# A change to a kernel

A Trainium2 kernel in raw Bass. Each change is traced through the code before it is run; then its result is given, and at the end why.

## The inputs

From the reference program:

~~~python
D_MODEL = 1024
BATCH = 1
SEQ = 256
DEPTH = 2
GRID_W = 64
CTX_LEN = 256
N_MIXERS = 3
N_LAYERS_A = (DEPTH + 2) // N_MIXERS
N_LAYERS_B = (DEPTH + 1) // N_MIXERS
N_LAYERS_C = DEPTH // N_MIXERS
N_MOD = 6
HEAD_DIM = 64
N_HEADS = D_MODEL // (2 * HEAD_DIM)
V_HEAD_DIM = 2 * HEAD_DIM
Q_BLOCK = 128
ROPE_THETA = 10000.0
D_FF = 4 * D_MODEL
HYENA_EMB_DIM = 33
HYENA_FILTER_ORDER = 64
HYENA_SHORT_WIDTH = 3
HYENA_DECAY_TARGET = 1e-2
HYENA_FAST_DECAY_PCT = 0.3
HYENA_SLOW_DECAY_PCT = 1.5
CONV_WIDTH = 31
NORM_EPS = 1e-6
LN_EPS = 1e-5
DEPTH_2 = 1
MIX = D_MODEL // 2
GM_CHUNK = 128
GM_GROUPS = 4
GM_GW = MIX // GM_GROUPS
CONV_WIDTH_2 = 4
LRU_BLOCKS = 8
LRU_BW = MIX // LRU_BLOCKS
LRU_C = 8.0
N_HEADS_2 = 8
HEAD_DIM_2 = MIX // N_HEADS_2
N_KV = 2
HPG = N_HEADS_2 // N_KV
CMP_LEN = 32
CMP_STRIDE = 16
SLC_LEN = 64
SLC_TOPN = 8
WIN = 512
NSA_Q = N_HEADS_2 * HEAD_DIM_2
NSA_KV = N_KV * HEAD_DIM_2
POOL_WINDOWS = (2, 4, 8, 16)
POOL_GROUPS = len(POOL_WINDOWS)
EPS = 1e-6
def setup_inputs(seed=0):
    out = dict(first_inputs(seed))
    for name, value in second_inputs(seed + 1).items():
        if name != "x":
            out[name + "_2"] = value
    return out
def setup_inputs(seed=0):
    import zlib
    import numpy as np
    out = dict(_drawn_inputs(seed))
    spreads = {}
    factors = {'hy_b_short': 2.827,
     'hy_b_out': 29.431,
     'gm_norm_g_2': 32.541,
     'gm_b_2': 27.744,
     'lru_ba_2': 64.0,
     'lru_bx_2': 51.35,
     'cmp_pe_2': 59.614,
     'pool_scale_2': 22.033,
     'router_b_group_2': 56.104,
     'router_b_expert_2': 42.949,
     'final_norm_g_2': 8.366,
     'attn_subln': 3.244,
     'hy_b_in': 4.776,
     'conv_b_2': 6.045,
     'lru_wa_2': 3.603,
     'norm2_g_2': 8.0}
    for name, (base, spread) in spreads.items():
        noise = np.random.default_rng([zlib.crc32(name.encode()), seed]).standard_normal(out[name].shape)
        drawn = base * np.exp(spread * noise) if base else spread * noise
        out[name] = jnp.asarray(drawn.astype(out[name].dtype))
    for name, factor in factors.items():
        out[name] = (out[name] * factor).astype(out[name].dtype)
    return out
~~~

## The kernel

This version passes the check below. Parts that the changes do not touch are left out, as marked.

~~~python
from contextlib import ExitStack
import math
import numpy as np
import concourse.bass as bass
from concourse import mybir
F32 = mybir.dt.float32
F32R = mybir.dt.float32r
ACT = mybir.ActivationFunctionType
ALU = mybir.AluOpType
AX = mybir.AxisListType.X
P = 128
D = 1024
KT = D // P
T = 256
# ... lines 15 to 17 left out
RING = 3
CW = 2048
# ... lines 20 to 34 left out
EPS = 1e-6
MASKED = -1e30
BRANCH_ORDER = (0, 3, 1, 2)
POOL_WINDOWS = (2, 4, 8, 16)
U0, V0, GATE0, REC0, Q0, KV0, NSAG0, XD0, MG0 = 0, 512, 1024, 1536, 2048, 2560, 3328, 3352, 3864
ATT_MODS = 8
# ... lines 41 to 48 stand in the diff
        return tuple(range(a, a + n))
    def mat(name, lead, c0):
        return (name, lead, 0, D, cols(c0, 256))
    def down(name, lead, c0):
        return (name, lead, 0, MIX, cols(c0, 512))
    def mlp(layer):
        return [mat("w_mlp_in", (layer,), 256 * j) for j in range(16)] + \
            [("w_mlp_out", (layer,), D * g, D, cols(256 * m, 256)) for m in range(4) for g in range(4)]
    out = [mat("attn_w_qkv", (0,), c0 + 256 * j) for c0 in (0, D, 2 * D) for j in range(4)]
    out += [mat("attn_w_out", (0,), 256 * j) for j in range(4)]
    out += mlp(0)
    out += [mat("hy_w_in", (0,), c0 + 256 * j) for c0 in (2 * D, D, 0) for j in range(4)]
# ... lines 61 to 64 left out
    for c in [kv(0) + kv(1), kv(2) + kv(4), qcol(0) + qcol(1), qcol(2) + qcol(3), kv(3) + kv(5), cols(NSAG0, 24)]:
        out.append(("w_in_2", (0,), 0, D, c))
    for c0 in (REC0, REC0 + 256, GATE0, GATE0 + 256, XD0, XD0 + 256, V0, V0 + 256, U0, U0 + 256):
        out.append(mat("w_in_2", (0,), c0))
    for n in BRANCH_ORDER:
        out += [mat("w_in_2", (0,), MG0 + D * n + 256 * j) for j in range(4)]
# ... lines 71 to 77 left out
    after = {w: 1 for w in range(4, 12)}
# ... lines 79 to 83 left out
    for w, entry in enumerate(out):
        at.append(len(stream))
        stream.append(entry)
        for _ in range(after.get(w, 0)):
            layer, tile = divmod(2 * len(mods) + START_TILES, 48)
            mods.append(len(stream))
            stream.append(mat("w_mod", (layer,), P * tile))
    assert 2 * len(mods) + START_TILES == 96
# ... lines 92 to 223 left out
def program(nc, A, out):
# ... lines 225 to 227 left out
    def s(name):
        if name not in sems:
            sems[name] = stack.enter_context(nc.semaphore(name))
        return sems[name]
# ... lines 232 to 246 left out
    def nth(tag, step, count):
        before = 0
        for t, n in turns_of[step]:
            if t == tag:
                return s(step), before + count
            before += n
        raise KeyError((tag, step))
# ... lines 254 to 295 left out
    class Chain:
        def __init__(self, eng, name):
            self.eng, self.sem, self.count, self.n, self.step = eng, s(name), 0, None, 0
        def tick(self, ins):
            self.count += 1
            ins.then_inc(self.sem, 1)
            return up(self.count, self.n, self.step)
        def __call__(self, ins):
            self.eng.wait_ge(self.sem, self.tick(ins))
# ... lines 305 to 309 left out
    with stack:
        def alloc(where, name, shape, dt=F32):
            return where.enter_context(nc.sbuf_tensor(name, [P, *shape], dt))
        raw = alloc(stack, "raw", [RING, CW])
# ... lines 314 to 320 left out
        uhi = alloc(stack, "uhi", [KT, T], F32R)
# ... lines 322 to 326 left out
        std = alloc(stack, "std", [T])
        rstd = alloc(stack, "rstd", [T])
# ... lines 329 to 332 left out
        small = alloc(stack, "small", [64])
        cvec = alloc(stack, "cvec", [KT, 2])
        csil = alloc(stack, "csil", [KT, 2])
        hdn = alloc(stack, "hdn", [T])
        zero = alloc(stack, "zero", [1], F32R)
        own_head = alloc(stack, "own_head", [HEADS], F32R)
        ps = stack.enter_context(nc.psum_tensor("ps", [P, 8, 512], F32))
        with ExitStack() as st:
# ... lines 341 to 343 left out
            with ExitStack() as st2:
# ... lines 345 to 348 left out
                ctx = alloc(st2, "ctx", [KT, T])
# ... lines 350 to 355 left out
        with ExitStack() as st:
            mstart = alloc(st, "mstart", [START_TILES // 2, CW])
# ... lines 358 to 402 left out
        with ExitStack() as st:
# ... lines 404 to 429 left out
            with ExitStack() as st2:
                utok_hi = alloc(st2, "utok_hi", [TT, D], F32R)
                utok_lo = alloc(st2, "utok_lo", [TT, D], F32R)
# ... lines 433 to 443 left out
        def ccol(name):
            c0, n = CONST[name]
            return con[:, c0:c0 + n]
        ones, ident, rot = ccol("ones"), ccol("ident"), ccol("rot")
# ... lines 448 to 456 left out
            return gm[:, 0, 0, :] if tag == "mix_in" else carry[:]
        def in_bank(layer, g):
            return (2, 0, 3)[g] if layer else g
        def mod_scale(layer, part, who):
            return modv[:, layer * 48 + part * 8:layer * 48 + part * 8 + 8, who]
# ... lines 462 to 467 stand in the diff
        tapf, tapb = sq[:, 0:4, :].rearrange("p (t a) c -> p t (a c)", t=TT), sq[:, 4:8, :].rearrange("p (t a) c -> p t (a c)", t=TT)
        poolw = macc[:].rearrange("p a c -> p (a c)")[:, 0:MT * P].rearrange("p (m c) -> p m c", m=MT)
        vc, cpe = hdn[:, 0:P], hdn[:, P:P + 2 * CMP_LEN].rearrange("p (c l) -> p c l", c=2)
        def hi_at(i):
            return whi[:, split_slot(i), :]
# ... lines 473 to 477 left out
        def raw_at(i):
            return raw[:, raw_slot(i), :] if raw_slot(i) < RING else ((raw_more[:, 0, :], raw_more[:, 1, :]) if i < I_HY else (flat(y[:]), spare[:], flat(xslots[:])[:, CW:2 * CW], raw_late[:, 0, :], raw_late[:, 1, :]))[raw_slot(i) - RING]
# ... lines 480 to 484 left out
        pair_x = ((uhi, ulo), (xhi, xlo))
# ... lines 486 to 503 left out
        slot_of = {n: MT * b for b, n in enumerate(BRANCH_ORDER)}
# ... lines 505 to 507 left out
        PAIR = {t: p for p, t in enumerate((9, 10, 11, 12, 13, 14, 15, 18, 19, 20))}
        block = stack.enter_context(nc.Block())
        @block.sync
        def _(sp):
            W = A["weights"]
            for dst, src in [(cvec[:], A["cvec"]), (con[:], A["const"]), (par[:], A["params"]),
                             (lamv, A["attn_lambda"].partition_broadcast(P))]:
# ... lines 515 to 525 stand in the diff
                    for j in range(RING):
                        sp.wait_ge(s("lo_ready"), n * RING + (first + j - RING + 1))
                        sp.dma_start(raw[:, (first + j) % RING, :], W[bass.ds(n * RING + (first + j), 1)].rearrange("a p c -> (a p) c"))\
                            .then_inc(s(f"raw_loaded{(first + j) % RING}"), 16)
                for i in range(last - rest, last):
                    sp.wait_ge(s("lo_ready"), i - RING + 1)
                    sp.dma_start(raw[:, i % RING, :], W[i]).then_inc(s(f"raw_loaded{i % RING}"), 16)
            load_in_turns(RING, I_MLP0)
            for i in range(I_MLP0, I_HY + RING):
                sp.wait_ge(s("lo_ready"), raw_before(i) + 1)
                sp.dma_start(raw_at(i), W[i]).then_inc(s(f"raw_loaded{raw_slot(i)}"), 16)
            load_in_turns(I_HY + RING, expert_at(1))
            sp.wait_ge(*routed("dve", "experts_known"))
            for x in range(1, EXPERTS):
                at = x - 1 if x < DENSE else DENSE - 1 + ORDER[x - DENSE]
                chunk = sp.value_load(first_chunk[0:1, at:at + 1], min_val=I_MOE, max_val=expert_at(EXPERTS - 1))
                for c in range(6):
                    i = expert_at(x) + c
                    if i == expert_at(DENSE):
                        sp.wait_ge(*routed("pe", "inputs_turned", 3))
                    elif i == expert_at(DENSE) + 4:
                        sp.wait_ge(s("moe_weighted"), 2 * DENSE)
                    elif i == MORE_SLOTS[5]:
                        sp.wait_ge(s("chunk_used"), expert_at(DENSE - 1) + 4)
                    elif i in (MORE_SLOTS[6], MORE_SLOTS[7]):
                        sp.wait_ge(s("gathered"), 4 * BATCHES)
                    else:
                        before = raw_before(i) if i > expert_at(DENSE) else i - RING
                        if before >= expert_at(DENSE) and is_small((before - expert_at(DENSE)) // 6):
                            sp.wait_ge(s("chunk_used"), before + 1)
                        else:
                            sp.wait_ge(s("lo_ready"), split_order(before) + 1)
                    sp.dma_start(raw_at(i), W[bass.ds(chunk + c, 1)].rearrange("a p c -> (a p) c")).then_inc(s(f"raw_loaded{raw_slot(i)}"), 16)
            for c, part in cuts("final", "normed"):
                sp.wait_ge(*nth("final", "normed", c + 1))
                sp.dma_start(out[:, part, :], y[:, part, :]).then_inc(s("stored"), 16)
            sp.wait_ge(s("stored"), 16 * len(cuts("final", "normed")))
        @block.gpsimd
        def _(pool):
            pool.wait_ge(s("chunk_used"), I_HY)
            for dst, src in [(fwo[0:HD, :], A["hy_filt_w_out"][:, 0:D]), (fwo[HD:P, :], A["hy_filt_w_out"][:, D:2 * D]), (dft[:], A["dft"]), (idft[:], A["idft"])]:
                pool.dma_start(dst, src).then_inc(s("hyena_loaded"), 16)
            pool.wait_ge(s("chunk_used"), I_PROJ)
            for dst, src in [(cpe, A["cmp_pe"]), (conb[:], A["const_b"]), (gmw[:], A["gm_ws"]),
                             (gmb[:].rearrange("p a b -> p (a b)"), A["gm_b"].partition_broadcast(P)), (poolw, A["pool_w"])]:
                pool.dma_start(dst, src).then_inc(s("mixer_loaded"), 16)
            pool.wait_ge(*nth("mlp1", "sumsq", 1))
            for dst, src in [(w1c[:], A["cmp_w1"]), (w2c[:], A["cmp_w2"])]:
# ... lines 574 to 578 left out
            for w, name in enumerate(("lru_wa", "lru_wx")):
                for o in range(2):
                    pool.dma_start(lruw[o * HD:(o + 1) * HD, w, :, o * HD:(o + 1) * HD], A[name][o]).then_inc(s("lru_loaded"), 16)
            pool.wait_ge(*nth("merged", "normed", 4))
            for dst, src in [(wr[:], A["router_w"]), (rb[:], A["router_b"].partition_broadcast(P)), (order4[:], A["order4"])]:
                pool.dma_start(dst, src).then_inc(s("router_loaded"), 16)
            pool.dma_start(conm[:], A["const_m"]).then_inc(s("router_loaded"), 16)
        @block.tensor
        def _(pe):
# ... lines 588 to 596 left out
            def idle_work(bank, n):
                for _ in range(n):
                    mm(ps[:, bank, 0:T], ones, ccol("cos"), start=True, stop=True)
# ... lines 600 to 603 left out
            def tiles(i, bank_of, xs, kts=8, width=2, cols=T, k0=0, first=True, last=True, x_wait=None, between=None, half_done=None):
# ... lines 605 to 625 left out
            def by_parts(step, tag, k):
                for c, part in cuts(tag, step):
                    if part.start == k:
                        pe.wait_ge(*nth(tag, step, c + 1))
# ... lines 630 to 662 left out
            def modulation(i, q, n=None, step=0, turn=0):
                pe.wait_ge(s("mod_drained"), up(q + 1, n, turn))
                weights_ready(i, n, step)
                for m in range(2):
                    ins = mm(ps[:, 7, m:m + 1], macc[:, i % RING, m * P:(m + 1) * P], ones[:, 0:1], start=True, stop=True)
                used(ins)
            def modulation_column(i, j):
# ... lines 670 to 672 left out
                for m in range(2):
                    ins = mm(ps[:, 7, 2 * j + m:2 * j + m + 1], macc[:, i % RING, m * P:(m + 1) * P], ones[:, 0:1], start=True, stop=True)
                used(ins)
            def modulation_rows(i, q):
                pe.wait_ge(s("mod_drained"), q)
                pe.wait_ge(s(f"raw_loaded{raw_slot(i)}"), 16 * raw_loads(i))
                for k in range(KT):
                    c = 32 * (k % 4)
                    mm(ps[c:c + 32, 7, 256:512], csil_wide[:, k, :], raw_at(i)[:, k * 256:(k + 1) * 256], start=k < 4, stop=k >= 4, tile_position=(0, c))
            def rows_summed(i):
                weights_ready(i)
                for m in range(2):
                    ins = mm(ps[:, 7, m:m + 1], macc[:, i % RING, m * P:(m + 1) * P], small[:, 28:29], start=True, stop=True)
                used(ins)
            def sum_part(tag, bank, c, src=sq):
                _, part = cuts(tag, "squares")[c]
                pe.wait_ge(*nth(tag, "squares", c + 1))
                if tag in CARRIED and c == 0:
                    mm(ps[:, bank, 0:T], ones, carry_of(tag), start=True, stop=False)
                for k in range(part.start, part.stop):
                    ins = mm(ps[:, bank, 0:T], ones, src[:, k, :], start=k == 0 and tag not in CARRIED, stop=k == KT - 1)
                if part.stop == KT:
                    ins.then_inc(s("sumsq"), 1)
            def sum_squares(tag, bank, src=sq):
                for c, _ in cuts(tag, "squares"):
                    sum_part(tag, bank, c, src)
            def filter_layer(j):
# ... lines 700 to 702 left out
                else:
                    pe.wait_ge(s("filter_sin"), j)
                    w, x = fw2[0:HD, j - 1, :], hdn[0:HD, :]
# ... lines 706 to 708 left out
            def filter_taps(half, t0):
# ... lines 710 to 716 left out
                for d in range(2):
                    a = slice(d * HD, (d + 1) * HD)
                    ins = mm(ps[:, b + d, :], hdn[a, t0 * P:(t0 + 1) * P], fwo[a, half * 512:half * 512 + 512], start=True, stop=True)
                ins.then_inc(s("filter_taps"), 1)
            def filter_spec(half, kind):
                pe.wait_ge(s("taps_ready"), 2 * half + 2)
                b = SPEC_BANK[half, kind]
                for k in range(2):
                    for t0 in range(TT):
                        ins = mm(ps[:, b + k, :], dft[:, t0, (2 * kind + k) * P:(2 * kind + k + 1) * P],
                                 (tapf if kind else taps)[:, t0, :], start=t0 == 0, stop=t0 == 1)
# ... lines 728 to 763 stand in the diff
                if of_mlp:
                    mm(ps[:, bank, 0:T], ones, carry[:], start=True, stop=False)
                for k in range(2):
                    mm(ps[:, bank, 0:T], ones, sq[:, k, :], start=k == 0 and not of_mlp, stop=False)
                pe.wait_ge(*nth(tag, "squares", 4))
                for k in (6, 7):
                    ins = mm(ps[:, bank, 0:T], ones, sq[:, k, :], start=False, stop=k == KT - 1)
                ins.then_inc(s("sumsq"), 1)
            lat, con_x = (uhi, ulo), (ctx_hi, ctx_lo)
# ... lines 773 to 778 left out
            for i, g, q in items(I_QKV, I_ATT):
# ... lines 780 to 785 left out
                weights_ready(i)
                if g < 4:
                    ins = tiles(i, lambda m, _: ps[:, b, m * T:(m + 1) * T], [lat]) if g else stage_first(i, b, "x")
                elif g < 8:
                    ins = tiles(i, lambda m, x_i: ps[:, b + m, (1 - x_i) * T:(2 - x_i) * T], [lat, con_x],
                                x_wait=("x", "ctx") if g == 4 else None)
# ... lines 792 to 797 stand in the diff
                    filter_layer(g - 7)
            def scores(u):
                hd, qt = divmod(u, 2)
                if u == 1:
                    pe.wait_ge(s("qkv_drained"), 12)
# ... lines 803 to 825 left out
            def sum_head_squares(hd):
                pe.wait_ge(s("o_squares"), hd + 1)
                pe.wait_ge(s("exps"), 16)
                return mm(ps[0:HEADS, 0, 0:T], ccol("pick")[:, 7 - hd:15 - hd], sq[:, hd, :], start=hd == 0, stop=hd == 7)
# ... lines 830 to 1157 left out
            pe.wait_ge(*nth("mixed", "h", 4))
# ... lines 1159 to 1192 left out
            def count_tokens():
# ... lines 1194 to 1200 left out
                mm(ps[:, 4, 160:176], ones, mask[:, 1, :], start=False, stop=True).then_inc(s("routed_by_pe"), 1)
# ... lines 1202 to 1325 left out
            def weights_loaded(i):
                pe.wait_ge(s(f"raw_loaded{raw_slot(i)}"), 16 * raw_loads(i))
# ... lines 1328 to 1445 left out
        def _(act):
            fn = nc.scalar.activation
            def split(i, n=None, step=0):
                if i >= n_chunks and n is None or i in MODS:
                    return
                sl = i % RING
                if n is None:
                    act.wait_ge(s(f"raw_loaded{raw_slot(i)}"), 16 * raw_loads(i))
                else:
                    act.wait_ge(s(f"raw_loaded{sl}"), up(16 * raw_loads(i), n, 16 * step // RING))
                if i >= RING:
                    act.wait_ge(s("chunk_used"), up((split_before(i) if n is None else i - RING) + 1, n, step))
                fn(hi_at(i) if n is None else whi[:, sl, :], raw_at(i) if n is None else raw[:, sl, :], ACT.Copy).then_inc(s("hi_ready"), 1)
# ... lines 1459 to 1461 left out
            eps = ccol("eps")
# ... lines 1463 to 1465 left out
            def root_ahead():
                fn(small[:, 60:61], eps, ACT.Sqrt)
            def root(tag, bank):
                act.wait_ge(*nth(tag, "sumsq", 1))
                if tag in CARRIED:
                    fn(carry_of(tag), ps[:, bank, 0:T], ACT.Sqrt, scale=1.0 / D).then_inc(s("std"), 1)
                elif tag in ("mlp0", "mlp1"):
                    fn(std[:], ps[:, bank, 0:T], ACT.Sqrt, scale=1.0 / D).then_inc(s("std"), 1)
                else:
                    fn(std[:], ps[:, bank, 0:T], ACT.Sqrt, bias=eps, scale=1.0 / D).then_inc(s("std"), 1)
            def high(tag, src, dst, shift=None):
                for c, part in cuts(tag, "hi"):
                    act.wait_ge(*nth(tag, "normed", c + 1))
                    if shift is None:
                        ins = fn(dst[:, part, :], src[:, part, :], ACT.Copy)
                    else:
                        for k in range(part.start, part.stop):
                            ins = fn(dst[:, k, :], src[:, k, :], ACT.Identity, bias=shift[:, k:k + 1])
                    ins.then_inc(s("hi"), 1)
            def next_squares(tag, prev, dst=sq):
                if tag in CARRIED:
                    act.wait_ge(*nth(prev, "std", 1))
                    fn(carry_of(tag), std[:], ACT.Square, scale=math.sqrt(EPS * D / P))
                for c, part in cuts(tag, "squares"):
                    act.wait_ge(*nth(prev, "h", c + 1))
                    fn(dst[:, part, :], h[:, part, :], ACT.Square).then_inc(s("squares"), 1)
            act.wait_ge(s("small_loaded"), 16 * 4)
            fn(csil[:], cvec[:], ACT.Tanh, scale=0.5).then_inc(s("c_tanh"), 1)
            fn(zero[:], eps, ACT.Copy, scale=0.0)
            act.wait_ge(s("x_loaded"), 16)
            act.wait_ge(s("lam_by_dve"), 1)
# ... lines 1497 to 1518 stand in the diff
                fn(hdn[0:n, :], farg[0:n, :], ACT.Sin).then_inc(s("filter_sin"), 1)
            act.wait_ge(*nth("x", "lo", 4))
            for dst, src in [(zfeat[0:33, :], A["zfeat"]), (fw1[0:33, :], A["hy_filt_w1"]), (fw2[0:HD], A["hy_filt_w2"]),
                             (fpar[0:HD, :], A["fpar"]), (fpar[HD:P, :], A["fpar"])]:
                act.dma_start(dst, src).then_inc(s("filter_loaded"), 16)
            for i, g, q in items(I_QKV, I_ATT):
# ... lines 1525 to 1529 left out
                if g < 4:
                    ins = fn(qbuf[:, 2 * g:2 * g + 2, :], ps[:, b, :].rearrange("p (m t) -> p m t", m=2), ACT.Copy)
                elif g < 8:
                    ins = fn(kbuf[:, 2 * (g - 4):2 * (g - 4) + 2, :], ps[:, b:b + 2, :], ACT.Copy)
                else:
                    v0 = (g - 8) * 256
# ... lines 1536 to 1542 stand in the diff
                if g == 10:
                    fn(small[:, 24:26], small[:, 22:24], ACT.Exp).then_inc(s("lam_by_act"), 1)
            def exps(u):
                act.wait_ge(s("max_ready"), u + 1)
                if u >= 2:
                    act.wait_ge(s("att_turned"), u - 1)
                for p in range(2):
                    ins = fn(ebuf[:, u % 2, p, :], ps[:, 2 * (u % 2) + p, :], ACT.Exp, scale=SCALE,
                             bias=small[:, 4 * (u % 2) + p:4 * (u % 2) + p + 1],
                             accum_out=small[:, 8 + 4 * (u % 2) + p:9 + 4 * (u % 2) + p])
                ins.then_inc(s("exps"), 1)
            def head_roots():
                act.wait_ge(s("o_sumsq"), 1)
                fn(std[0:HEADS, :], ps[0:HEADS, 0, 0:T], ACT.Sqrt, bias=eps[0:HEADS, :], scale=1.0 / P).then_inc(s("o_std"), 1)
# ... lines 1557 to 1576 left out
            for c in range(4):
                act.wait_ge(s("o_normed"), c + 1)
                fn(uhi[:, 2 * c:2 * c + 2, :], obuf[:, 2 * c:2 * c + 2, :], ACT.Copy).then_inc(s("o_hi"), 1)
            def take_rows(tag, i0, bias=None):
                for g in range(4):
                    product(i0 + g)
                    dst = slice(2 * g, 2 * g + 2)
                    if bias is None:
# ... lines 1585 to 1587 left out
                    else:
                        for m in range(2):
                            ins = fn(sq[:, 2 * g + m, :], ps[:, g, m * T:(m + 1) * T], ACT.Square, bias=pcol(bias, 2 * g + m, 1))
                        ins.then_inc(s("squares"), 1)
                        for m in range(2):
                            fn(y[:, 2 * g + m, :], ps[:, g, m * T:(m + 1) * T], ACT.Identity, bias=pcol(bias, 2 * g + m, 1))
# ... lines 1594 to 1601 left out
            def relu_squared(tag, g, c, n=None, step=0):
# ... lines 1603 to 1605 left out
                act.sem_inc(s("mlp_free"), 1)
# ... lines 1607 to 1664 left out
            act.wait_ge(*nth("hy_in", "lo", 4))
            act.dma_start(y[:].rearrange("p a c -> p (a c)"), A["decay"].rearrange("p t c -> p (t c)")).then_inc(s("decay_loaded"), 16)
# ... lines 1667 to 1701 left out
            fn(lru[:, 1, :], lru[:, 0, :], ACT.Exp, scale=-1.0).then_inc(s("lam_by_act"), 1)
            for g in range(16):
# ... lines 1704 to 1707 left out
                if g == 0:
                    act.wait_ge(s("blocks_ready"), 1)
                    act.sem_inc(s("proj_drained"), 1)
# ... lines 1711 to 1716 left out
                elif g == 5:
                    fn(std[0:24, :], src[0:24, 0:T], ACT.Tanh, scale=0.5).then_inc(s("proj_drained"), 1)
# ... lines 1719 to 1741 left out
            fn(sm[:, 2:4], sm[:, 0:2], ACT.Sqrt, bias=eps, scale=1.0 / MIX).then_inc(s("v_std"), 1)
            def beside(t):
# ... lines 1744 to 1748 left out
                if t == 2:
                    part("gm", slot_of[0], y[:, 0:MT, :])
                    act.wait_ge(s("rec_gates"), 1)
                    for w in range(2):
                        for m in range(MT):
                            ins = fn(mixb[:, 4 * w + m, :], ps[:, 2 + 2 * w + m // 2, (m % 2) * T:(m % 2 + 1) * T], ACT.Tanh, scale=0.5,
                                     bias=lru[:, 8 + w, m:m + 1])
                        ins.then_inc(s("rec_tanh"), 1)
                if t == 3:
# ... lines 1758 to 1760 left out
                    fn(mixb[:, 0:4, :], mixb[:, 0:4, :], ACT.Exp, scale=-1.0).then_inc(s("decay_ready"), 1)
                if t == 4:
                    act.wait_ge(s("rec_power"), 1)
                    fn(rec[:, :, 0:T], rec[:, :, 0:T], ACT.Sqrt).then_inc(s("rec_root"), 1)
                if t == 5:
                    part("lru", slot_of[1], rec[:, :, 0:T])
                if t == 6:
                    act.wait_ge(s("cmp_shifted"), 1)
                    fn(cmp_p, cmp_p, ACT.Exp, scale=SCALE).then_inc(s("cmp_exp"), 1)
# ... lines 1770 to 1772 left out
            def nsa_exp(u):
# ... lines 1774 to 1777 left out
                for b in range(2):
                    w = 4 * (u % 2) + b
                    ins = fn(nsa_e[:, u % 2, b, 0:(qt + 1) * P], ps[:, u % 2, b * T:b * T + (qt + 1) * P], ACT.Exp, scale=SCALE,
                             bias=sm[:, 8 + w:9 + w], accum_out=sm[:, 16 + w:17 + w])
# ... lines 1782 to 1799 left out
            def merged_high(c):
                part = cuts("merged", "hi")[c][1]
                act.wait_ge(*nth("merged", "normed", c + 1))
                fn(uhi[:, part, :], y[:, part, :], ACT.Copy, scale=0.5).then_inc(s("hi"), 1)
            for t in range(24):
# ... lines 1805 to 1813 left out
                if g < 4:
                    if n:
                        act.wait_ge(s("gated_free"), 2 * n - 1 + g // 2)
                    fn(gated[:, 2 * g:2 * g + 2, :], halves(ps[:, 6 + g % 2, :]), ACT.Tanh, scale=0.5).then_inc(s("mg_tanh"), 1)
                    act.wait_ge(s("mg_tanh"), 4 * n + g + 1)
                    act.sem_inc(s("mg_free"), 1)
# ... lines 1820 to 1827 left out
            for g in range(4):
# ... lines 1829 to 1832 left out
                act.wait_ge(*nth("mixed", "h", g + 1))
                fn(sq[:, part, :], h[:, part, :], ACT.Square).then_inc(s("squares"), 1)
                act.wait_ge(*nth("moe_in", "normed", g + 1))
# ... lines 1836 to 1913 left out
            def small_expert(q):
# ... lines 1915 to 1927 left out
                for j in range(2):
                    product(c0 + 4 + j)
                    fn(slot_y[0][:, 256 * j:256 * j + 256], ps[:, 2 + j, 0:256], ACT.Copy, scale=slot_w[:, r:r + 1]).then_inc(s("y_hi"), 1)
# ... lines 1931 to 1941 left out
        def _(dve):
            tt, ts, stt = nc.vector.tensor_tensor, nc.vector.tensor_scalar, nc.vector.scalar_tensor_tensor
            chain = Chain(dve, "dve_chain")
            def split(i, n=None, step=0):
                if i >= n_chunks and n is None:
                    return
                sl = i % RING
                if i in MODS:
                    weigh(i, n, step)
                    return
                dve.wait_ge(s("hi_ready"), up(weights_up_to(i), n, weights_up_to(i + step) - weights_up_to(i)))
                if n is None:
                    tt(lo_at(i), raw_at(i), f32(hi_at(i)), ALU.subtract).then_inc(s("lo_ready"), 1)
                else:
                    tt(wlo[:, sl, :], raw[:, sl, :], f32(whi[:, sl, :]), ALU.subtract).then_inc(s("lo_ready"), 1)
            def last_weighed(i):
                return max([m for m in MODS if m < i and m % RING == i % RING], default=-1)
            def weigh(i, n=None, step=0, ks=range(KT)):
                sl = i % RING
                if 0 in ks:
                    dve.wait_ge(s(f"raw_loaded{raw_slot(i)}"), up(16 * raw_loads(i), n, 16 * step // RING))
                    if i >= RING:
                        dve.wait_ge(s("chunk_used"), up(i - RING + 1, n, step) if n is not None else last_weighed(i) + 1)
                acc = macc[:, sl, :]
# ... lines 1966 to 1972 left out
            def modulation(i, q, n=None, step=0, turn=0):
                dve.wait_ge(s("chunk_used"), up(i + 1, n, step))
                t0 = START_TILES + 2 * q
                dst = slice(t0, t0 + 2) if n is None else bass.ds(n * (2 * turn) + t0, 2)
                b0 = PCOL["b_mod"][0]
                bias = par[:, b0 + t0:b0 + t0 + 2] if n is None else par[:, bass.ds(n * (2 * turn) + (b0 + t0), 2)]
                tt(modv[:, dst, 0:1].rearrange("p a b -> p (a b)"), ps[:, 7, 0:2], bias, ALU.add).then_inc(s("mod_drained"), 1)
            def modulated(i):
                dve.wait_ge(s("mod_drained"), mods_before(i) + 1)
            def scale_of(slot, gain, layer, part, who=0):
                chain(stt(coef[:, slot, :], mod_scale(layer, part, who), 1.0, gain, ALU.add, ALU.mult))
            def gate_of(slot, gain, layer, part):
                chain(tt(coef[:, slot, :], mod_scale(layer, part, 0), gain, ALU.mult))
            def low(tag, src, hi, lo, shift=None):
                for c, part in cuts(tag, "lo"):
                    dve.wait_ge(*nth(tag, "hi", (c + 1) * (len(cuts(tag, "hi")) // len(cuts(tag, "lo")))))
                    if shift is None:
                        ins = tt(lo[:, part, :], src[:, part, :], f32(hi[:, part, :]), ALU.subtract)
                    else:
                        for k in range(part.start, part.stop):
                            ins = stt(lo[:, k, :], src[:, k, :], shift[:, k:k + 1], f32(hi[:, k, :]), ALU.add, ALU.subtract)
                    ins.then_inc(s("lo"), 1)
            def prenorm(tag, src, dst, gain):
                if tag not in ("x", "ctx"):
                    dve.wait_ge(*nth(tag, "std", 1))
                    chain(nc.vector.reciprocal(rstd[:], carry_of(tag) if tag in CARRIED else std[:]))
                for c, part in cuts(tag, "normed"):
                    for k in range(part.start, part.stop):
                        ins = stt(dst[:, k, :], src[:, k, :], gain[:, k:k + 1], rstd[:], ALU.mult, ALU.mult)
                    ins.then_inc(s("normed"), 1)
            def add_quarter(tag, c):
                if c:
                    dve.wait_ge(*nth(tag, "squares", c + 1))
# ... lines 2006 to 2008 left out
            def postnorm(tag, slot):
                dve.wait_ge(*nth(tag, "std", 1))
                by = std[:]
                if tag != "post0":
                    by = rstd[:]
                    chain(tt(by, by, std[:], ALU.mult))
                parts = cuts(tag, "h")
                marks = []
                def scaled(c):
                    a = h[:, parts[c][1], :]
                    marks.append(chain.tick(tt(a, a, over_tiles(by, a.shape[1]), ALU.mult)))
                scaled(0)
                for c, part in parts:
                    if c + 1 < len(parts):
                        scaled(c + 1)
                    dve.wait_ge(chain.sem, marks[c])
                    for k in range(part.start, part.stop):
                        ins = stt(h[:, k, :], y[:, k, :], coef[:, slot, k:k + 1], h[:, k, :], ALU.mult, ALU.add)
                    ins.then_inc(s("h"), 1)
            def inverse():
                chain(nc.vector.reciprocal(rstd[:], std[:]))
            def scaled_input(tag, shift):
                for c, part in cuts(CARRIED[tag], "h"):
                    dve.wait_ge(*nth(CARRIED[tag], "h", c + 1))
                    for k in range(part.start, part.stop):
                        ins = ts(y[:, k, :], h[:, k, :], coef[:, 3, k:k + 1], None, ALU.mult)
                chain(ins)
                dve.wait_ge(*nth(tag, "std", 1))
                for k in range(KT):
# ... lines 2038 to 2063 stand in the diff
               over_cols(pcol("b_mod", 0, START_TILES), 2), ALU.add).then_inc(s("mod_drained"), 1)
            dve.wait_ge(s("mod_drained"), 1)
            scale_of(0, pcol("mix_pre", 0, 8), 0, 1, 0)
            scale_of(1, pcol("mix_pre", 0, 8), 0, 1, 1)
            prenorm("x", h, y, coef[:, 0])
# ... lines 2069 to 2076 stand in the diff
                tmp = sq[:, 2 * (r % 2):2 * (r % 2) + 2, :]
                x = qbuf[:, 2 * r:2 * r + 2, :] if r < 4 else kbuf[:, 2 * (r - 4):2 * (r - 4) + 2, T:2 * T]
                tt(tmp, ps[:, 4 + r % 2, :].rearrange("p (m t) -> p m t", m=2), sinb, ALU.mult).then_inc(s("rope_drained"), 1)
                chain(tt(x, x, cosb, ALU.mult))
                dve.wait_ge(s("rope_drained"), r + 1)
                tt(x, x, tmp, ALU.add).then_inc(s("roped_all"), 1)
            def filter_argument(j):
# ... lines 2084 to 2092 left out
                chain(ts(a, ps[0:n, 6, 0:T], fpar[0:n, j:j + 1], fpar[0:n, 3:4], ALU.add, ALU.mult))
                chain(ts(r, a, 1.0 / (2.0 * math.pi), magic, ALU.mult, ALU.add))
                chain(ts(r, r, magic, None, ALU.subtract))
                chain(stt(a, r, -c1, a, ALU.mult, ALU.add))
                chain(stt(a, r, -c2, a, ALU.mult, ALU.add))
                ts(a, a, top, -top, ALU.min, ALU.max).then_inc(s("filter_arg"), 1)
            for i, g, q in items(I_QKV, I_ATT):
                if g is None:
                    modulation(i, q)
                if i + RING <= I_ATT + 1:
# ... lines 2103 to 2113 stand in the diff
                if 1 <= g <= 8:
                    rope(g - 1)
                if 7 <= g <= 9:
                    filter_argument(g - 7)
            def max_of(u):
                dve.wait_ge(s("scores"), u + 1)
                w = 4 * (u % 2)
                chain(nc.vector.tensor_reduce(small[:, w + 2:w + 4], ps[:, 2 * (u % 2):2 * (u % 2) + 2, :], AX, ALU.max))
                ts(small[:, w:w + 2], small[:, w + 2:w + 4], -SCALE, None, ALU.mult).then_inc(s("max_ready"), 1)
            def combine(u):
                dve.wait_ge(s("exps"), u + 1)
                w = 8 + 4 * (u % 2)
                r, share = small[:, w + 2:w + 4], small[:, w + 1:w + 2]
                chain(nc.vector.reciprocal(r, small[:, w:w + 2]))
                if u >= 2:
                    dve.wait_ge(s("att_turned"), u - 1)
                ready = chain.tick(stt(share, small[:, w:w + 1], small[:, 26:27], r[:, 1:2], ALU.mult, ALU.mult))
                ts(diag[:, u % 2, :], ident, r[:, 0:1], None, ALU.mult)
                dve.wait_ge(chain.sem, ready)
                both = ebuf[:, u % 2, 0, :]
                stt(both, ebuf[:, u % 2, 1, :], share, both, ALU.mult, ALU.add).then_inc(s("att_ready"), 1)
# ... lines 2135 to 2139 left out
            def first_columns():
                dve.wait_ge(s("chunk_used"), I_ATT + 2)
                q = MODS.index(I_ATT)
                t0 = START_TILES + 2 * q
# ... lines 2144 to 2146 left out
            def lambda_of():
                dve.wait_ge(s("lam_by_act"), 1)
                chain(tt(small[:, 26:27], small[:, 25:26], small[:, 24:25], ALU.subtract))
                chain(ts(small[:, 26:27], small[:, 26:27], -LAM_INIT, None, ALU.add))
                chain(ts(small[:, 27:28], pcol("subln"), 1.0 - LAM_INIT, None, ALU.mult))
# ... lines 2152 to 2174 left out
            chain(nc.vector.reciprocal(rstd[0:HEADS, :], std[0:HEADS, :]))
            chain(nc.vector.tensor_copy(root_parts[0], rstd[0:HEADS, :]))
            tt(root_parts[1], rstd[0:HEADS, :], f32(root_parts[0]), ALU.subtract).then_inc(s("o_rstd"), 1)
# ... lines 2178 to 2182 left out
            def low_heads(c):
                a = slice(2 * c, 2 * c + 2)
                dve.wait_ge(s("o_hi"), c + 1)
                tt(ulo[:, a, :], obuf[:, a, :], f32(uhi[:, a, :]), ALU.subtract).then_inc(s("o_lo"), 1)
# ... lines 2187 to 2294 left out
            for half in range(2):
# ... lines 2296 to 2305 left out
                dve.sem_inc(s("yspec_ready"), 1)
            def low_conv(c):
                dve.wait_ge(*nth("hy", "hi", c + 1))
                a = slice(2 * c, 2 * c + 2)
                tt(ulo[:, a, :], hv[:, a, :], f32(uhi[:, a, :]), ALU.subtract).then_inc(s("lo"), 1)
# ... lines 2311 to 2335 left out
            def softplus_of_minus_lambda():
                lam, e, z, z2, acc = pcol("lam"), lru[:, 1, :], lru[:, 2, :], lru[:, 4, :], lru[:, 3, :]
# ... lines 2338 to 2417 left out
            def beside(t):
# ... lines 2419 to 2442 left out
                if t == 4:
                    dve.wait_ge(s("decay_ready"), 1)
                    chain(tt(sq[:, 4:8, :], rate, rate, ALU.mult))
                    stt(pw, sq[:, 4:8, :], 1.0, pw, ALU.add, ALU.mult).then_inc(s("rec_power"), 1)
# ... lines 2447 to 2473 left out
            def nsa_max(u):
# ... lines 2475 to 2481 left out
                ts(sm[:, w:w + 2], sm[:, w + 2:w + 4], -SCALE, None, ALU.mult).then_inc(s("nsa_max"), 1)
# ... lines 2483 to 2509 left out
            def low_merged(c):
                part = cuts("merged", "lo")[c][1]
                dve.wait_ge(*nth("merged", "hi", c + 1))
                stt(ulo[:, part, :], y[:, part, :], 0.5, f32(uhi[:, part, :]), ALU.mult, ALU.subtract).then_inc(s("lo"), 1)
            for t in range(24):
# ... lines 2515 to 2518 left out
                if g >= 4:
# ... lines 2520 to 2532 left out
                    if n < 3:
# ... lines 2534 to 2536 left out
                        dve.sem_inc(s("gated_free"), 1)
# ... lines 2538 to 2545 left out
            for g in range(4):
# ... lines 2547 to 2549 left out
                dve.wait_ge(*nth("mixed", "h", g + 1))
# ... lines 2551 to 2556 left out
                dve.wait_ge(*nth("moe_in", "hi", g + 1))
                tt(xlo[:, a, :], y[:, a, :], f32(xhi[:, a, :]), ALU.subtract).then_inc(s("lo"), 1)
            dve.wait_ge(*nth("moe_in", "std", 1))
            chain(nc.vector.reciprocal(rstd[:], std[:]))
            dve.wait_ge(s("router"), 1)
            tt(hdn[0:20, :], ps[0:20, 6, 0:T], rstd[0:20, :], ALU.mult).then_inc(s("routed_by_dve"), 1)
# ... lines 2563 to 2603 left out
            ts(mask[:], cb[:], 0.0, None, ALU.is_gt).then_inc(s("routed_by_dve"), 1)
            def rank_experts():
# ... lines 2606 to 2614 left out
                ts(perm[0:EXPERTS, :], mcol("count")[0:EXPERTS, 0:EXPERTS], rank[0:EXPERTS, 0:1], None, ALU.is_equal).then_inc(s("routed_by_dve"), 1)
                chain(tt(place[:], ps[:, 4, 128:160].rearrange("p (t e) -> p t e", t=TT), mask[:], ALU.mult))
                ts(place[:], place[:], 1.0, None, ALU.subtract).then_inc(s("routed_by_dve"), 1)
# ... lines 2618 to 2621 left out
            def scaled_gate(x, j):
                dve.wait_ge(s("chunk_used"), expert_at(x) + j + 1)
                tt(sg[:, 2 * j:2 * j + 2, :], halves(ps[:, j, :]), over_tiles(rstd[:], 2), ALU.mult).then_inc(s("moe_scaled"), 1)
# ... lines 2625 to 2650 left out
            for x in range(DENSE):
# ... lines 2652 to 2674 left out
                if x == 1:
                    tt(y[:], y[:], over_tiles(rstd[:], KT), ALU.mult).then_inc(s("routed_by_dve"), 1)
# ... lines 2677 to 2697 left out
                elif x == 3:
# ... lines 2699 to 2701 left out
                    nc.vector.tensor_reduce(slot_w[:, 0:LARGE], sums[:, 0:LARGE], AX, ALU.add).then_inc(s("routed_by_dve"), 1)
# ... lines 2703 to 2714 left out
            def large_expert(q):
# ... lines 2716 to 2720 left out
                stt(slot_mid, ps[:, 1, :], slot_w[:, r:r + 1], slot_sg, ALU.mult, ALU.mult).then_inc(s("moe_gated"), 1)
# ... lines 2722 to 2731 left out
            def small_expert(q):
# ... lines 2733 to 2741 left out
                for j in range(2):
                    dve.wait_ge(s("y_hi"), 2 * q + j + 1)
                    a = slice(256 * j, 256 * j + 256)
                    stt(slot_y[1][:, a], ps[:, 2 + j, 0:256], slot_w[:, r:r + 1], f32(slot_y[0][:, a]), ALU.mult, ALU.subtract).then_inc(s("y_lo"), 1)
# ... lines 2746 to 2759 left out
def laid_out(x):
# ... lines 2761 to 2763 left out
    for i, (name, lead, r0, rows, cols) in enumerate(STREAM):
# ... lines 2765 to 2771 left out
        width = CW // k
# ... lines 2773 to 2812 left out
~~~

## The check

Each version is built for the chip and then run in the instruction-level simulator with its race detector on. The run must end, and the outputs must be finite and agree with the reference within bounds. A version can fail by a data race, a semaphore race, a deadlock, NaN or inf, wrong values, a read of memory that it has not written, or a refusal by the build. The simulator fills memory that was never written with NaN and refuses most reads of bytes that still belong to an earlier tile.

## Change 1, to the kernel above

~~~diff
--- before.py
+++ after.py
@@ -41,8 +41,6 @@
 CARRIED = {"mlp0_in": "post0", "hy_in": "mlp0", "mlp1_in": "post1", "mix_in": "mlp1"}
 START_TILES = 16
 MLP0_SLOTS = (3, 4, 2, 0, 1)
-START_PIECES = ((0, 0, 256), (2, 0, 256), (4, 0, 256), (5, 0, 256), (6, 0, 256))
-START_WEIGHED = (1, 3, 7)
 START_BANKS = (0, 1, 2, 3, 6)
 def weight_stream():
     def cols(a, n):
@@ -462,6 +460,7 @@
         ctx_squares = gap[:].rearrange("p (a t) -> p a t", a=KT)
         lamv = std[:]
         start_row = sq[:].rearrange("p a t -> p (a t)")
+        csil_pair = start_acc[:, 0, 0, :].rearrange("p (k c) -> p k c", k=KT)
         zfeat, fw1, fw2 = y[:, 0, :], y[:, 1, 0:HD], y[:, 1, HD:3 * HD].rearrange("p (a d) -> p a d", a=2)
         farg, frnd, fpar = y[:, 2, :], y[:, 3, :], y[:, 5, 0:4]
         decay = y[:].rearrange("p (t a) c -> p t (a c)", t=TT)
@@ -515,11 +514,12 @@
                 sp.dma_start(dst, src).then_inc(s("small_loaded"), 16)
             sp.dma_start(h[:], A["x"]).then_inc(s("x_loaded"), 16)
             for j in range(4):
+                if j == 3:
+                    sp.dma_start(raw[:, 0, :], W[0]).then_inc(s("raw_loaded0"), 16)
                 sp.dma_start(mstart[:, 2 * j:2 * j + 2, :], A["mod_start"][:, 2 * j:2 * j + 2, :]).then_inc(s(f"start_loaded{j}"), 16)
-            for i in range(RING):
-                sp.dma_start(raw[:, i, :], W[i]).then_inc(s(f"raw_loaded{i}"), 16)
-                if i == 0:
-                    sp.dma_start(ctx[:], A["ctx"]).then_inc(s("ctx_loaded"), 16)
+            sp.dma_start(raw[:, 1, :], W[1]).then_inc(s("raw_loaded1"), 16)
+            sp.dma_start(ctx[:], A["ctx"]).then_inc(s("ctx_loaded"), 16)
+            sp.dma_start(raw[:, 2, :], W[2]).then_inc(s("raw_loaded2"), 16)
             def load_in_turns(first, last):
                 turns, rest = divmod(last - first, RING)
                 with sp.Fori(0, turns) as n:
@@ -728,36 +728,29 @@
                 ins.then_inc(s("filter_spec"), 1)
             pe.wait_ge(s("c_silu"), 1)
             def start_rows(n):
-                j, c0, width = START_PIECES[n]
-                pe.wait_ge(s(f"start_loaded{j // 2}"), 16)
+                pe.wait_ge(s(f"start_loaded{n // 2}"), 16)
+                if n >= len(START_BANKS):
+                    pe.wait_ge(s("start_copied"), n - len(START_BANKS) + 1)
                 for k in range(KT):
-                    w = k * 2 * P + c0
-                    ins = mm(ps[0:2, START_BANKS[n], 0:width], csil[:, k, :], mstart[:, j, w:w + width], start=k == 0, stop=k == KT - 1)
+                    c = 32 * (k % 4)
+                    ins = mm(ps[c:c + 32, START_BANKS[n % len(START_BANKS)], 0:256], csil_pair[:, k, :], mstart[:, n, k * 256:(k + 1) * 256],
+                             start=k < 4, stop=k >= 4, tile_position=(0, c))
                 ins.then_inc(s("start_rows"), 1)
             def turn_rows(n):
-                j, c0, width = START_PIECES[n]
                 pe.wait_ge(s("start_copied"), n + 1)
-                for m in range(width // P):
-                    tile = 2 * j + c0 // P + m
-                    ins = nc.tensor.transpose(ps[:, 7, 2 * tile:2 * tile + 2], start_row[0:2, 256 * n + m * P:256 * n + (m + 1) * P], ident[0:2, 0:2])
-                return ins
-            def sum_weighted(n):
-                pe.wait_ge(s("start_weighted"), n + 1)
-                for w in range(2):
-                    for m in range(2):
-                        c = 4 * START_WEIGHED[n] + 2 * m + w
-                        ins = mm(ps[:, 7, c:c + 1], start_acc[:, n, w, m * P:(m + 1) * P], ones[:, 0:1], start=True, stop=True)
+                for m in range(2):
+                    tile = 2 * n + m
+                    ins = mm(ps[:, 7, 2 * tile:2 * tile + 2], start_row[:, 256 * n + m * P:256 * n + (m + 1) * P], small[:, 29:31], start=True, stop=True)
                 return ins
             sum_squares("x", 4)
-            for n in range(5):
+            for n in range(START_TILES // 2):
                 start_rows(n)
-            for n in range(2):
-                turn_rows(n)
-                sum_weighted(n)
-            for n in range(2, 5):
-                turn_rows(n)
-            sum_weighted(2).then_inc(s("mod_start"), 1)
-            sum_squares("ctx", 5, src=ctx_squares)
+                if n:
+                    turn_rows(n - 1)
+                if n % 2:
+                    idle_work(5, 3)
+            turn_rows(START_TILES // 2 - 1).then_inc(s("mod_start"), 1)
+            idle_work(5, 3)
             def sum_quarters(tag, bank):
                 of_mlp = tag in ("mlp0", "mlp1")
                 pe.wait_ge(s("quarters"), quarters_of(tag, 3))
@@ -792,6 +785,8 @@
                 else:
                     ins = by_token(i, lambda tt: ps[:, b + tt // 2, (tt % 2) * 256:(tt % 2) * 256 + 256], [con_x, lat])
                 used(ins)
+                if g == 1:
+                    sum_squares("ctx", 6, src=ctx_squares)
                 if 1 <= g <= 8:
                     rope(g - 1)
                 if 7 <= g <= 9:
@@ -1497,22 +1492,23 @@
             fn(own_head[0:HEADS, :], ident[0:HEADS, 0:HEADS], ACT.Copy)
             def copy_rows(n):
                 act.wait_ge(s("start_rows"), n + 1)
-                width = START_PIECES[n][2]
-                fn(start_row[0:2, 256 * n:256 * n + width], ps[0:2, START_BANKS[n], 0:width], ACT.Copy).then_inc(s("start_copied"), 1)
+                fn(start_row[:, 256 * n:256 * n + 256], ps[:, START_BANKS[n % len(START_BANKS)], 0:256], ACT.Copy).then_inc(s("start_copied"), 1)
             squares("x", h)
             root("x", 4)
-            for n in range(4):
+            for n in range(6):
                 copy_rows(n)
             split(0)
-            copy_rows(4)
+            for n in range(6, START_TILES // 2):
+                copy_rows(n)
+            high("x", y, uhi, mod_scale(0, 0, 0))
+            split(1)
             act.wait_ge(s("ctx_loaded"), 16)
-            act.wait_ge(s("start_weighted"), 3)
             squares("ctx", ctx, ctx_squares)
-            high("x", y, uhi, mod_scale(0, 0, 0))
-            act.wait_ge(*nth("ctx", "sumsq", 1))
-            fn(hdn[:], ps[:, 5, 0:T], ACT.Sqrt, bias=eps, scale=1.0 / D).then_inc(s("std"), 1)
-            for i in range(1, RING):
+            for i in range(2, RING):
                 split(i)
+            def root_of_context():
+                act.wait_ge(*nth("ctx", "sumsq", 1))
+                fn(hdn[:], ps[:, 6, 0:T], ACT.Sqrt, bias=eps, scale=1.0 / D).then_inc(s("std"), 1)
             def filter_sin(j):
                 act.wait_ge(s("filter_arg"), j + 1)
                 n = P if j == 2 else HD
@@ -1536,7 +1532,8 @@
                     ins = fn(vbuf[:, :, v0:v0 + 256], ps[:, b:b + 2, :].rearrange("p b (t c) -> p (b t) c", t=2), ACT.Copy)
                 ins.then_inc(s("qkv_drained"), 1)
                 split(i + RING)
-                if g == 0:
+                if g == 1:
+                    root_of_context()
                     high("ctx", ctx, ctx_hi, mod_scale(0, 0, 1))
                 if 7 <= g <= 9:
                     filter_sin(g - 7)
@@ -2038,26 +2035,16 @@
                     stt(y[:, k, :], carry[:], shift[:, k:k + 1], y[:, k, :], ALU.mult, ALU.add).then_inc(s("normed"), 1)
             dve.wait_ge(s("c_tanh"), 1)
             chain(stt(csil[:], csil[:], 1.0, cvec[:], ALU.add, ALU.mult))
-            ts(csil[:], csil[:], 0.5, None, ALU.mult).then_inc(s("c_silu"), 1)
+            chain(ts(csil[:], csil[:], 0.5, None, ALU.mult))
+            chain(ts(start_acc[:, 0, 0, :], ccol("cos"), 0.0, None, ALU.mult))
+            chain(nc.vector.tensor_reduce(small[:, 29:31], ident.rearrange("p (j c) -> p c j", c=32)[:, 0:2, :], AX, ALU.add))
+            nc.vector.tensor_copy(csil_pair[:, :, 0:2], csil[:]).then_inc(s("c_silu"), 1)
             lv = lamv.rearrange("p (a b d) -> p a b d", a=2, b=2)
             lp = rstd[:, 0:2 * HD].rearrange("p (a d) -> p a d", a=2)
             chain(tt(lp, lv[:, :, 0, :], lv[:, :, 1, :], ALU.mult))
             nc.vector.tensor_reduce(small[:, 22:24], lp, AX, ALU.add).then_inc(s("lam_by_dve"), 1)
-            for n, j in enumerate(START_WEIGHED):
-                if n == 2:
-                    dve.wait_ge(*nth("x", "std", 1))
-                    chain(nc.vector.reciprocal(rstd[:], std[:]))
-                dve.wait_ge(s(f"start_loaded{j // 2}"), 16)
-                marks = [None, None]
-                for k in range(KT):
-                    for w in range(2):
-                        acc, m, c = start_acc[:, n, w, :], mstart[:, j, k * 256:(k + 1) * 256], csil[:, k, w:w + 1]
-                        if k:
-                            dve.wait_ge(chain.sem, marks[w])
-                        ins = stt(acc, m, c, acc, ALU.mult, ALU.add) if k else ts(acc, m, c, None, ALU.mult)
-                        marks[w] = chain.tick(ins)
-                dve.wait_ge(chain.sem, marks[1])
-                dve.sem_inc(s("start_weighted"), 1)
+            dve.wait_ge(*nth("x", "std", 1))
+            chain(nc.vector.reciprocal(rstd[:], std[:]))
             split(0)
             dve.wait_ge(s("mod_start"), 1)
             tt(modv[:, 0:START_TILES, :], ps[:, 7, 0:2 * START_TILES].rearrange("p (m w) -> p m w", m=START_TILES),
@@ -2069,8 +2056,6 @@
             low("x", y, uhi, ulo, mod_scale(0, 0, 0))
             for i in range(1, RING):
                 split(i)
-            dve.wait_ge(*nth("ctx", "std", 1))
-            chain(nc.vector.reciprocal(rstd[:], hdn[:]))
             cosb, sinb = over_tiles(ccol("cos"), 2), over_tiles(ccol("sin"), 2)
             def rope(r):
                 dve.wait_ge(s("roped"), r + 1)
@@ -2103,11 +2088,13 @@
                     split(i + RING)
                 if g is None:
                     continue
-                if g == 0:
+                if g == 1:
+                    dve.wait_ge(*nth("ctx", "std", 1))
+                    chain(nc.vector.reciprocal(rstd[:], hdn[:]))
                     prenorm("ctx", ctx, ctx, coef[:, 1])
-                if g == 1:
+                if g == 2:
                     low("ctx", ctx, ctx_hi, ctx_lo, mod_scale(0, 0, 1))
-                if g == 2:
+                if g == 3:
                     chain(ts(csil_wide[:].rearrange("p k c -> p (k c)"), ccol("cos"), 0.0, None, ALU.mult))
                     chain(nc.vector.tensor_copy(csil_wide[:, :, 0:1], csil[:, :, 0:1]))
                     chain(nc.vector.tensor_reduce(small[:, 28:29], ident[:, 0:P:32], AX, ALU.add))
~~~

### Trace

1. The diff in order.
- Constants: `START_PIECES` and `START_WEIGHED` go.
- New view: `csil_pair` over `start_acc[:, 0, 0, :]`.
- SP: W[0] moves ahead of the fourth `mstart` load; ctx is issued between W[1] and W[2].
- PE start: `start_rows` makes 8 column-tiled products into banks 0,1,2,3,6. `turn_rows` multiplies by `small[:, 29:31]` into bank 7. `idle_work` runs on bank 5.
- PE g==1: the ctx sum moves here, into bank 6.
- ACT: 8 row copies, `high("x")` before the ctx squares, and `root_of_context` at g==1.
- DVE: the weighing loop is gone and `csil_pair` and `small[:, 29:31]` are built. ctx prenorm is at g==1, ctx low at g==2, `csil_wide` at g==3.

2. SP loads. Does each semaphore still count one transfer? `raw_loaded0..2` get 16 each, `start_loaded0..3` 16 each and `ctx_loaded` 16. `load_in_turns(RING, ...)` is untouched. Every consumer waits on the semaphore of its own buffer, directly or through ACT's waits, so issue order carries no correctness.

3. `csil_pair`. The old accumulators had rows of 256, so the view is [128, 8, 32]. `ccol("cos")` is T = 256 wide, so the zeroing shape matches. DVE waits `c_tanh`, and ACT raises that after `small_loaded` 64, so `con` has landed. The csil scaling, zeroing and reduction are each under `chain(...)`, which waits for completion. The final `tensor_copy(csil_pair[:, :, 0:2], csil[:]).then_inc(s("c_silu"), 1)` writes [128, 8, 2] from [128, 8, 2]. PE's `c_silu` wait therefore covers csil_pair and small 29:31.

4. Selector. `ident` viewed as "p (j c) -> p c j" with c=32 is [128, 32, 4]. Slice 0:2 reduced over the last axis gives [128, 2]: column w is 1 where p % 32 == w. Printed uses of `small` are 0..15, 22..28 and 60, so no visible clash.

5. `start_rows(n)`. k=0..3 open quadrants at partitions 0, 32, 64, 96 with `start=True`; k=4..7 add in the same quadrants. The Trainium skill's PSUM page says `first_mm` clears bits over the bank times the quadrants written, so opening quadrant 32 does not disturb quadrant 0. Each 32-row block holds rows 0 and 1 as partial sums and zeros elsewhere, so all 128 partitions are written. Output partition 32j goes with `tile_position=(0, c)`, the form `modulation_rows` has. The single increment is on k=7; the Trainium skill's TensorE page says matmuls complete in program order, so it covers all eight.

6. Values. `turn_rows` computes, for output column w, the sum over p of start_row[p, m] times selector[p, w]. That is the sum of the four partials, placed at 2·tile + w with tile = 2n + m. DVE reads bank 7 as "(m w)" with m=16, which agrees. Each start=True clears bits only, and nothing accumulates in bank 7, so earlier columns keep their data.

7. Bank reuse. n=5 takes bank 0 after `start_copied` ≥ 1; n=6 takes bank 1 after ≥ 2; n=7 takes bank 2 after ≥ 3. n=4 has bank 6. `turn_rows(7)` waits for 8 before PE reaches the QKV loop, so all row banks are drained. Bank 4's x sum is read by ACT's root before copy 0, and rope writes it later. Bank 5 receives only idle products until rope(1), all on PE.

8. `sq`. Copy n writes columns 256n..256n+255; n=7 ends at 2048, which is 8·256. PE's last read of the x squares precedes `sumsq`, which ACT's root waited on. DVE's next printed write of sq is rope's `tmp`, after `mod_start`, the increment on the last turning product. That closes the reuse.

9. Start progress. PE needs `start_copied` n for turn n-1; ACT copies 0..5 need start_rows 1..6. For copy 5, PE must pass start_rows(5) after turn_rows(3), which needs four copies, and ACT has made them. ACT's split(0) needs only W[0]. Copies 6 and 7 follow likewise. DVE's split(0) waits for ACT's split(0), then `mod_start`, and `high("x")` waits for the prenorm after that. No cycle.

10. Removed `start_weighted` wait before the ctx squares. Could `ctx_squares`, in `gap`, share bytes with mstart? The allocation lines are left out. DVE no longer reads mstart. ACT has waited `start_rows` 8 and, through `high("x")`, `mod_start`. Every reader of mstart, csil_pair and start_row is finished by then under any placement.

11. `rstd` and `std`. `lp` lies in rstd and `lamv` in std. The reduction over lp raises `lam_by_dve`; ACT waits for that before root writes std, and DVE waits for that root before `reciprocal(rstd[:], std[:])`. Both reuses are ordered.

12. g==1 hand-off. PE: `used(ins)` comes first, then the ctx sum. ACT: drain, `split(i + RING)`, then the sumsq wait. The split needs chunk_used for this chunk, already raised. DVE: `split(i + RING)` needs ACT's split, which precedes the root; then std, prenorm, rope(0). ACT's `high` waits for that prenorm. DVE's ctx low at g==2 waits for hi, and PE asks for ctx only at `g == 4`. The chain ends without a loop. The product and rope wait lines are partly left out, but no printed wait points backwards.

13. Is the longer life of ctx_squares, hdn or bank 6 a hazard? ACT copies into qbuf at g=0, while PE reads gap at g=1. Whether gap and qbuf are disjoint is in omitted allocations, and nothing printed shows an overlap. hdn is next written by `filter_sin` at g=7, after DVE's `filter_arg`, which follows its reciprocal. Bank 6 is next written by filter_layer(0) at g=7, after PE's ctx wait at g=4, which implies the root read it.

14. Counters. x precedes ctx in squares, sumsq, std, normed, hi and lo, as before. `coef[:, 1]` is written before the loop. `csil_wide` at g==3 still precedes every modulation item, since those follow chunks 4..11.

15. No fault is found. The riskiest new access is the reuse of banks 0 to 2, closed by `pe.wait_ge(s("start_copied"), n - len(START_BANKS) + 1)`. The residual doubt is the unseen placement of gap. The forecast is a pass.

Verdict before the run: it passes the check (chance of passing: 88 in 100).

### Result

The version passed the check. It also gave the right result on a Trainium2 chip.

## Why change 1 passed

A near version failed with a data race:

~~~text
PsumBankConflict: PSUM bank conflict (core 0): PE WRITE(ps) and the earlier Activation READ(ps) both use PSUM bank 5, partitions 0-31, and nothing orders them: the earlier instruction is Activation instruction #41 and engine PE is only synchronized with Activation instructions through #39.
Prior Instruction I-11865 : ACT Activation wait:S[sumsq]>=2 out=[dt.float32@hdn_set:[[256, 128], [1, 256]]] in=[dt.float32@ps_set+2560:[[4096, 128], [1, 256]], dt.float32@con_set+897:[[913, 128], [1, 1]], 0.0009765625, 0] func=ActivationFunctionType.Sqrt  update:S[std]++1
[cut]
~~~

From that version to this one:

~~~diff
--- before.py
+++ after.py
@@ -787,5 +787,5 @@
                 used(ins)
                 if g == 1:
-                    sum_squares("ctx", 5, src=ctx_squares)
+                    sum_squares("ctx", 6, src=ctx_squares)
                 if 1 <= g <= 8:
                     rope(g - 1)
@@ -1509,5 +1509,5 @@
             def root_of_context():
                 act.wait_ge(*nth("ctx", "sumsq", 1))
-                fn(hdn[:], ps[:, 5, 0:T], ACT.Sqrt, bias=eps, scale=1.0 / D).then_inc(s("std"), 1)
+                fn(hdn[:], ps[:, 6, 0:T], ACT.Sqrt, bias=eps, scale=1.0 / D).then_inc(s("std"), 1)
             def filter_sin(j):
                 act.wait_ge(s("filter_arg"), j + 1)
~~~

The easiest place to break is the PSUM bank of the moved context sum. At g == 1 PE runs `sum_squares("ctx", 6, src=ctx_squares)`, and ACT reads the sum in `root_of_context`. Bank 6 is next written by the filter layer at g == 7, the product that DVE reads as `ps[0:n, 6, 0:T]`. Before that, PE takes `x_wait=("x", "ctx") if g == 4`. The context's low part follows ACT's `high("ctx", ...)`, which ACT issues after the root and which waits for DVE's prenorm, itself behind the `std` wait. So the read has finished.

The near version used bank 5 in both hunks. DVE's rope reads `ps[:, 4 + r % 2, :]`, and PE calls `rope(g - 1)`, so rope(1) at g == 2 writes bank 5, with the g == 4 wait still ahead. The message names ACT's Sqrt into `hdn` at `ps_set+2560`, which is 5 · 512, waiting `S[sumsq]>=2`, and says PE is synchronized only through #39 while the read is #41. The PE instruction is not named; rope(1) is the likely one.

The deciding rule is in the message and in the Trainium skill's PSUM page: two engines on one bank and quadrant need an order between them.

The trace in hindsight. The forecast was right. Step 13 decided it: bank 6 is next written at g=7, after PE's ctx wait at g=4, which implies the root's read. Step 7 had the other half, "Bank 5 receives only idle products until rope(1)", but did not say why bank 5 would fail for the sum. Step 15 ranked the reuse of banks 0 to 2 as riskiest; the near run points to the context sum's bank instead. Steps 10, 12 and 13 touched left-out lines: the placement of `gap`, the product and rope waits, and the overlap of `gap` with `qbuf`. The pass settles these for the simulator; the chip run gave the right result.

To carry over. When a sum and its reader on another engine move into a loop, list the next writer of that PSUM bank on each later trip, and check that its engine has already waited on something that follows the read.
